# A change to a kernel

A Trainium2 kernel in raw Bass. Each change is traced through the code before it is run; then its result is given, and at the end why.

## The inputs

From the reference program:

~~~python
D_MODEL = 1024
BATCH = 1
SEQ = 128
DEPTH = 2
DEC_BATCH = 1
DEC_SEQ = 128
PAST_LEN = 128
GRID_W = 64
D_RWKV = 512
RWKV_HEAD = 64
N_RWKV_HEADS = D_RWKV // RWKV_HEAD
LORA_W = 64
LORA_A = 64
LORA_G = 128
RWKV_COLS = (D_RWKV, D_RWKV, D_RWKV, LORA_W, LORA_W, LORA_A, LORA_A, LORA_G)
D_RWKV_PROJ = 3 * D_RWKV + 2 * LORA_W + 2 * LORA_A + LORA_G
DECAY_SCALE = math.exp(-0.5)
GN_EPS = 64e-5
D_HYENA = 512
HYENA_ORDER = 2
HYENA_EMB = 33
HYENA_BANDS = (HYENA_EMB - 1) // 2
HYENA_HIDDEN = 64
HYENA_SHORT = 3
HYENA_FAST_DECAY = 0.3
HYENA_SLOW_DECAY = 1.5
HYENA_TARGET = 1e-2
D_HYENA_PROJ = (HYENA_ORDER + 1) * D_HYENA
N_BRANCH = 2
D_IN_PROJ = D_RWKV_PROJ + D_HYENA_PROJ + N_BRANCH * D_MODEL
D_FF = 2816
N_EXPERTS = 8
TOP_K = 2
D_FF_EXPERT = 1408
N_DENSE = (DEPTH + 1) // 2
N_MOE = DEPTH // 2
N_MOD = 6
DEEPNORM_ALPHA = (2 * DEPTH) ** 0.25
DEEPNORM_BETA = (8 * DEPTH) ** -0.25
LN_EPS = 1e-5
POS_BASE = 10000.0
N_KEYS = 48
~~~

The reference program's inputs, by name, type and shape:

~~~text
x_prompt: float32 [1, 128, 1024]
x_sample: float32 [1, 128, 1024]
c: float32 [1, 1024]
state_wkv: float32 [1, 2, 2, 8, 64, 64]
c_ctx: float32 [1024]
w_ada: float32 [2, 1024, 6144]
b_ada: float32 [2, 6144]
w_in: float32 [2, 1024, 5504]
rwkv_mu: float32 [2, 2, 1920]
rwkv_w0: float32 [2, 2, 512]
rwkv_w2: float32 [2, 2, 64, 512]
rwkv_a0: float32 [2, 2, 512]
rwkv_a2: float32 [2, 2, 64, 512]
rwkv_g2: float32 [2, 128, 512]
rwkv_k_k: float32 [2, 512]
rwkv_k_a: float32 [2, 512]
rwkv_r_k: float32 [2, 8, 64]
rwkv_gn_w: float32 [2, 512]
rwkv_gn_b: float32 [2, 512]
hy_conv_w: float32 [2, 3, 1536]
hy_conv_b: float32 [2, 1536]
hy_f1: float32 [2, 33, 64]
hy_fb1: float32 [2, 64]
hy_f2: float32 [2, 64, 64]
hy_fb2: float32 [2, 64]
hy_f3: float32 [2, 64, 2048]
hy_skip: float32 [2, 2, 512]
w_pa: float32 [2, 512, 1024]
w_pb: float32 [2, 512, 1024]
w_o: float32 [2, 1024, 1024]
ln_g: float32 [2, 2, 1024]
ln_b: float32 [2, 2, 1024]
ffn_w_in: float32 [1, 1024, 5632]
ffn_w_out: float32 [1, 2816, 1024]
router_w: float32 [1, 1024, 8]
router_b: float32 [1, 8]
exp_w_in: float32 [1, 8, 1024, 2816]
exp_w_out: float32 [1, 8, 1408, 1024]
~~~

## The kernel

This version passes the check below. Parts that the changes do not touch are left out, as marked.

~~~python
import math
from contextlib import ExitStack
import numpy as np
import concourse.bass as bass
from concourse import mybir
F32 = mybir.dt.float32
F32R = mybir.dt.float32r
U8 = mybir.dt.uint8
ALU = mybir.AluOpType
ACT = mybir.ActivationFunctionType
AX = mybir.AxisListType
P = 128
D = 1024
KB = D // P
T = 128
G = 2
TOK = G * T
LAYERS = 2
DR = 512
NH, HD = 8, 64
RB = 15
# ... lines 22 to 25 left out
GN_EPS = 64e-5
LN_EPS = 1e-5
ALPHA = (2 * LAYERS) ** 0.25
D_FF = 2816
FF_E = 1408
NE = 8
EMB, HID = 33, 64
# ... lines 33 to 38 stand in the diff
NREF = 2
OUTPUT = REFINE + 1 + 2 * NREF
STEPS = OUTPUT + 2
CLOCK_OF = [0, 2, 3] + list(range(5, STEPS + 2))
HALF = (CLOCK_OF[-1] + 1) // 2
FILL_TO = 19
# ... lines 45 to 50 left out
def shape_constants():
# ... lines 52 to 89 left out
    return {"c_ident": f4(np.eye(P)), "c_tri": f4(tri), "c_dft": f4(dft), "c_masks": f4(masks), "c_level": f4(level),
# ... lines 91 to 103 stand in the diff
            items += [("ht", *turned, 0), ("ht", *turned, 1), ("ht_done", *turned)]
        return items + [("affine", l, w)]
    sched += [("ht", 0, 0, 0), ("ht", 0, 0, 1), ("ht_done", 0, 0)]
# ... lines 107 to 130 stand in the diff
                    continue
                sched.append(("scan", l, b, CLOCK_OF.index(clock - b * HALF)))
                slot += 1
                sched += [item for due, item in pending if due <= slot]
# ... lines 135 to 151 stand in the diff
        sched += [("barrier",), ("sine", l, 0), ("gn", l, 0), rest[0][0], ("sine", l, 1), rest[0][1], ("gn", l, 1),
# ... lines 153 to 163 left out
        sched += norm(l, 1, (l + 1, 0) if l + 1 < LAYERS else None)
# ... lines 165 to 171 stand in the diff
        elif what == "merge":
# ... lines 173 to 176 left out
            tiles += [("gate", *a), ("up", *a)]
# ... lines 178 to 180 left out
def in_blocks(i):
    if i < 7:
        return [2 * i, 2 * i + 1]
    if i == 7:
        return [14]
    return [RB + 2 * (i - 8), RB + 2 * (i - 8) + 1]
class Steps:
    def __init__(self, engine, own):
        self.engine, self.own, self.count, self.also = engine, own, 0, []
# ... lines 190 to 192 left out
    def wait_for(self, other, value):
        self.also.append((other, value))
    def wait(self):
        if self.count:
            self.engine.wait_ge(self.own, self.count)
        for other, value in self.also:
            self.engine.wait_ge(other, value)
        self.also = []
def build(nc, A, y_prompt, y_sample, new_state):
    ctx = ExitStack()
    with ctx:
        cursor = [16512]
        def sb(name, shape, dt=F32, at=None):
            size = int(np.prod(shape[1:])) * (1 if dt == U8 else 4)
            size = (size + 31) // 32 * 32
            if at is None:
                at = cursor[0]
                cursor[0] += size
            return nc.alloc_sbuf_tensor_at(name, shape, dt, offset=at)
# ... lines 212 to 219 left out
        IDENT = sb("IDENT", [P, P])
# ... lines 221 to 235 left out
        BADT = sb("BADT", [P, LAYERS, 48])
# ... lines 237 to 245 stand in the diff
        F2 = sb("F2", [HID, HID])
# ... lines 247 to 262 left out
        RW = at(0, "RW", [P, RB, TOK])
        SGW = at(3840, "SGW", [P, 4, DR])
        VT = at(5888, "VT", [P, G, DR])
        KK = at(6912, "KK", [P, 4, TOK])
        YT = at(6912, "YT", [P, 4, TOK])
# ... lines 268 to 298 left out
        TMP = at(19968, "TMP", [P, 4, TOK])
        TMP2 = at(22016, "TMP2", [P, 4, TOK])
        TMP3 = at(18944, "TMP3", [P, 4, TOK])
        YAH = at(22016, "YAH", [P, 4, TOK], F32R)
        YAL = at(23040, "YAL", [P, 4, TOK], F32R)
        BONUS = at(4096, "BONUS", [P, 4, TOK])
        GATE = at(23040, "GATE", [P, 4, TOK])
# ... lines 306 to 313 left out
        HDT = at(24832, "HDT", [HID, 2, T])
# ... lines 315 to 339 left out
        PS = ctx.enter_context(nc.psum_tensor("PS", [P, 8, 512], F32))
        sched, tiles = schedule()
        NT = len(tiles)
        number = {t: n for n, t in enumerate(tiles)}
        def opening(tile):
            return tile[0] == "ada"
# ... lines 346 to 350 left out
        tile_done = sem("tile_done")
# ... lines 352 to 371 left out
        def tile_source(n):
# ... lines 373 to 383 left out
            elif kind in ("gate", "up"):
                half = D_FF if l % 2 == 0 else FF_E
                c = (kind == "up") * half + i * 256
                src = (A["ffn_w_in"][l // 2] if l % 2 == 0 else A["exp_w_in"][l // 2, e])[:, c:c + w]
# ... lines 388 to 405 stand in the diff
            return read_no[max(n for n, t in enumerate(tiles) if t[0] == "gate" and t[1] == l)]
        def dve_reads_through(l):
            return read_no[max(n for n, t in enumerate(tiles) if t[0] == "up" and t[1] == l)]
# ... lines 409 to 412 left out
        dve_read = sem("dve_read")
        barriers, seen = {}, 0
        for at_, item in enumerate(sched):
            barriers[at_] = seen
            seen += item[0] == "barrier"
        first_of = {}
        for at_, item in enumerate(sched):
# ... lines 420 to 425 left out
        def ev(name):
            if name not in E:
                E[name] = sem(name)
            return E[name]
# ... lines 430 to 462 left out
        def _(pool):
# ... lines 464 to 488 left out
            def keys_of(l, b):
# ... lines 490 to 511 left out
                pool.tensor_scalar(BKE[x][:, :, :], BK[x][:, :, 0, :], EX[x][:, 0, end:end + 1], None, ALU.mult)\
                    .then_inc(ev(f"ends{x}"), 1)
            def stage_wait(item):
# ... lines 515 to 523 stand in the diff
# ... lines 524 to 528 left out
                pool.tensor_tensor(YT[:, :, :], YT[:, :, :], GATE[:, :, :], ALU.mult).then_inc(ev("ya"), 1)
            for l in range(LAYERS):
                if l == 0:
                    layer_params(l)
                if l > 0:
# ... lines 534 to 540 stand in the diff
# ... lines 541 to 543 left out
                stage_wait(("scan", l, 7, STEPS - 1))
# ... lines 545 to 559 left out
        def _(pe):
            mm = pe.matmul
            def ready(n):
                if split(n):
                    pe.wait_ge(hi_ready, 4 * split_no[n] + 4)
                    pe.wait_ge(lo_ready, 4 * split_no[n] + 4)
                else:
                    pe.wait_ge(ring_in[n % RING], 16 * (n // RING + 1))
            def bank_free(n):
                old = last_in_bank[n]
# ... lines 570 to 577 stand in the diff
                work = [(b, kb) for b in range(w // P) for kb in range(k)]
                for b, kb in work[len(work) * part // parts:len(work) * (part + 1) // parts]:
# ... lines 580 to 582 left out
                    mm(out, h[:, kb, c], lo[:, kb, :], start=False, stop=False)
# ... lines 584 to 589 stand in the diff
                pe.wait_ge(ev("cond_silu"), 1)
            def bias():
# ... lines 592 to 596 left out
            def consts():
                pe.wait_ge(const_in, NCONST)
                pe.wait_ge(ev("ones_set"), 1)
# ... lines 600 to 623 stand in the diff
# ... lines 624 to 627 left out
                for kb in range(KB):
                    last = pe.transpose(PS[:, 2 + 2 * g + kb // 4, (kb % 4) * P:(kb % 4 + 1) * P],
                                        X[:, g, kb * P:(kb + 1) * P], IDENT[:, :])
# ... lines 631 to 644 stand in the diff
                        mm(PS[:, 2 + 2 * d + g, :], WLOW[q, g * T:(g + 1) * T], W2[q, :], start=True, stop=False, skip_group_check=True)
                        for b in range(4):
# ... lines 647 to 657 stand in the diff
                    for b in range(4):
                        o = (d * 4 + b) * HD
# ... lines 660 to 666 stand in the diff
                bk = [2 + 3 * x, 3 + 3 * x, 4 + 3 * x]
                four = lambda bank, s: PS[:, bank, s * T:(s + 1) * T]
                half = lambda bank, s: PS[:, bank, s * HD:(s + 1) * HD]
# ... lines 670 to 766 left out
            def head_sums(src, which, bank):
                for b in range(4):
                    last = mm(PS[:, bank + b // 2, (b % 2) * TOK:(b % 2 + 1) * TOK], HEAD[:, which, :], src[:, b, :],
                              start=True, stop=True)
# ... lines 771 to 788 stand in the diff
# ... lines 789 to 791 left out
            def filt(l, part):
                if part in (0, 1):
                    if part == 0:
# ... lines 795 to 801 stand in the diff
                else:
                    o = part - 2
# ... lines 804 to 810 stand in the diff
# ... lines 811 to 959 left out
        def _(act):
            steps = Steps(act, sem("act_steps"))
            fn = act.activation
            def make_hi(n):
# ... lines 964 to 967 left out
                if m >= 2:
                    prev = next(q for q in range(n - 1, -1, -1) if split(q) and split_no[q] == m - 2)
                    act.wait_ge(tile_done, prev + 1)
# ... lines 971 to 978 stand in the diff
                    prev = next(o for o in range(n - 1, -1, -1) if split(o) and split_no[o] == m - 2)
                    act.wait_ge(tile_done, prev + 1)
                c = slice(q * TILE // 4, (q + 1) * TILE // 4)
                fn(WH[:, m % 2, c], WRING[:, n % RING, c], ACT.Copy).then_inc(hi_ready, 1)
            def cond():
                act.dma_start(COND[0:8, :], A["c_ctx"].rearrange("(k p) -> k p", p=P)).then_inc(cond_in, 16)
                act.dma_start(COND[8:16, :], A["c"][0].rearrange("(k p) -> k p", p=P)).then_inc(cond_in, 16)
                act.dma_start(IDENT[:, :], A["c_ident"]).then_inc(cond_in, 16)
# ... lines 987 to 992 left out
# ... lines 993 to 1008 stand in the diff
# ... lines 1009 to 1011 left out
                for kb in range(4):
                    steps(fn(HTF[:, kb, t], PS[:, 2 + 2 * g, kb * P:(kb + 1) * P], ACT.Identity,
                             bias=MODT[:, l, shift + kb, g:g + 1], scale=MODT[:, l, scale + kb, g:g + 1]))
                steps.wait()
                fn(HTH[:, 0:4, t], HTF[:, 0:4, t], ACT.Copy).then_inc(ev("ht_hi"), 1)
                steps.wait_for(ev("ht_hi"), 2 * (2 * l + w) + g + 1)
                if l == 1 and w == 1 and g == 1:
                    fn(RWH[:, :, :], RW_[:, :, :], ACT.Copy).then_inc(ev("router_hi"), 1)
# ... lines 1020 to 1023 left out
# ... lines 1024 to 1033 stand in the diff
                    elif b < RB + HB:
                        c = b - RB
                        last = fn(HY[:, c, :], src, ACT.Identity, scale=PT[:, ROW_AT["cw1"] + c:ROW_AT["cw1"] + c + 1],
# ... lines 1037 to 1064 stand in the diff
                i, blk, d = l * 8 + b, b // 2, b % 2
# ... lines 1066 to 1068 left out
                if step == 0:
# ... lines 1070 to 1074 left out
                    fn(AA[x][:, :], PS[:, bk[1], 0:TOK], ACT.Tanh, bias=A0H[:, c:c + 1], scale=0.5).then_inc(ev(f"rate{x}"), 1)
# ... lines 1076 to 1082 left out
                elif FIRST_LEVEL <= step < REFINE - 1:
                    lv = step - FIRST_LEVEL
                    act.wait_ge(ev(f"update{x}"), j * LEVELS + lv + 1)
                    fn(FM[x][:, :, :], four(bk[0]), ACT.Copy).then_inc(ev(f"level{x}"), 1)
# ... lines 1087 to 1090 left out
                elif step == OUTPUT + 1:
# ... lines 1092 to 1095 left out
                    act.dma_start(new_state[0, l, d, 2 * blk:2 * blk + 2].rearrange("h v k -> v h k"), SFS[x][:, :, :])\
# ... lines 1097 to 1109 stand in the diff
            def filt(l, part):
                if part >= 2:
                    o = part - 2
                    first, third = ((4, 6), (2, 7))[o]
                    act.wait_ge(ev("spec_ps"), 2 * l + o + 1)
# ... lines 1115 to 1121 stand in the diff
                    act.wait_ge(ev("zT_ps"), 2 * (2 * l + o) + g + 1)
                    own = bank_of[number["in", l, 21, 0]]
                    bank = own if o and g else 1 - own
                    fn(ZT[:, g, :], PS[:, bank, :], ACT.Copy).then_inc(ev("zT"), 1)
# ... lines 1126 to 1204 left out
        def _(dve):
            steps = Steps(dve, sem("dve_steps"))
            tt, ts, stt = dve.tensor_tensor, dve.tensor_scalar, dve.scalar_tensor_tensor
            def param(name, b):
                return PT[:, ROW_AT[name] + b:ROW_AT[name] + b + 1]
            def make_lo(n):
# ... lines 1211 to 1213 left out
                k, w = tile_width(n)
# ... lines 1215 to 1232 stand in the diff
                for x in range(LAYERS):
# ... lines 1234 to 1238 left out
            def consts():
# ... lines 1240 to 1245 left out
            def params(l):
# ... lines 1247 to 1252 left out
                steps(ts(KAM[:, :], PT[:, ROW_AT["ka"]:ROW_AT["ka"] + 4], -0.5, 1.0, ALU.mult, ALU.add))
# ... lines 1254 to 1268 stand in the diff
                dve.wait_ge(ev("xT"), (2 * l + w) * 4 + 2 * g + 2)
# ... lines 1270 to 1277 left out
                tt(HTL[:, :, t], HTF[:, :, t], HTH[:, :, t].bitcast(F32), ALU.subtract).then_inc(ev("ht_lo"), 1)
                steps.wait_for(ev("ht_lo"), 2 * (2 * l + w) + g + 1)
                if l == 1 and w == 1 and g == 1:
                    dve.wait_ge(ev("router_hi"), 1)
                    tt(RWL[:, :, :], RW_[:, :, :], RWH[:, :, :].bitcast(F32), ALU.subtract).then_inc(ev("router_lo"), 1)
# ... lines 1283 to 1285 left out
                steps.wait()
# ... lines 1287 to 1306 stand in the diff
                            steps(last)
                    if side == 0:
                        steps.wait()
            def keys(l):
                steps.wait()
# ... lines 1312 to 1323 stand in the diff
            def wprep(l):
                steps.wait()
                dve.sem_inc(ev("glow"), 1)
# ... lines 1327 to 1334 stand in the diff
                bk = [2 + 3 * x, 3 + 3 * x, 4 + 3 * x]
                q4 = lambda m: m.rearrange("p (a t) -> p a t", a=1).broadcast_to([P, 4, T])
                flat = lambda t_: t_.rearrange("p a n -> p (a n)")
                def off_block(lv):
                    dve.wait_ge(ev(f"turned{x}"), j * LEVELS + lv + 1)
# ... lines 1340 to 1406 left out
                elif step == OUTPUT:
                    dve.wait_ge(ev(f"y_ps{x}"), j + 1)
                    src = PS[:, bk[0], 0:TOK]
                    if d == 0:
                        dve.tensor_copy(YT[:, blk, :], src).then_inc(ev(f"y_added{x}"), 1)
                    else:
                        dve.wait_ge(ev("y_added0"), j + 1)
                        tt(YT[:, blk, :], YT[:, blk, :], src, ALU.add).then_inc(ev(f"y_added{x}"), 1)
                    if b >= 6:
                        dve.wait_ge(ev(f"y_added{x}"), j + 1)
            def gn(l, part):
                two = lambda x: x.rearrange("p (a b) t -> p a (b t)", a=2)
# ... lines 1419 to 1444 stand in the diff
                x, k_ = HDT[:, 0, :], HDT[:, 1, :]
# ... lines 1446 to 1657 left out
                    {"mix": mix, "split": split_tile, "bias": bias, "consts": consts, "params": params, "col": col, "keys": keys, "key_norms": key_norms,
                     "values": values, "ht": ht, "ht_done": ht_done, "wprep": wprep, "scan": scan,
                     "gn": gn, "sine": sine, "filter": filt, "conv": conv, "merge": merge, "gates": gates,
                     "resid": resid, "affine": affine, "router": router,
                     "pair": pair, "down": down}[what](*a)
# ... lines 1663 to 1676 left out
~~~

## The check

Each version is built for the chip and then run in the instruction-level simulator with its race detector on. The run must end, and the outputs must be finite and agree with the reference within bounds. A version can fail by a data race, a semaphore race, a deadlock, NaN or inf, wrong values, a read of memory that it has not written, or a refusal by the build. The simulator fills memory that was never written with NaN and refuses most reads of bytes that still belong to an earlier tile.

## Change 1, to the kernel above

~~~diff
--- before.py
+++ after.py
@@ -33,6 +33,7 @@
 RING = 3
 ADA = 6 * D // 256
 ADA_HEAD = 2 * D // 256
+ADA_GROUPS = [(0, 0, ADA_HEAD), (0, ADA_HEAD, ADA), (1, 0, ADA_HEAD), (1, ADA_HEAD, ADA)]
 TILE = 2048
 LEVELS = 7
 FIRST_LEVEL, REFINE = 4, 4 + LEVELS
@@ -91,13 +92,17 @@
             "c_feats": f4(feats.T), "c_window": f4(np.stack([window, window_b], 1)), "c_pos": f4(pos),
             "c_head": f4(np.stack([head, head / HD], 1)),
             "c_rank": f4(np.broadcast_to(NE - np.arange(NE), (P, NE)))}
+def group_of(l, j):
+    return next(g for g, (m, first, end) in enumerate(ADA_GROUPS) if m == l and first <= j < end)
+def group_tiles(g):
+    l, first, end = ADA_GROUPS[g]
+    return [(l, j) for j in range(first, end)]
 def schedule():
     sched = [("cond",)]
     for j in range(ADA_HEAD):
-        sched.append(("ada", 0, j, 0, 2))
-        sched += [("turn", 0, j - 1), ("col", 0, j - 1)] if j else [("bias",)]
-        sched += [("ada", 0, j, 1, 2), ("row", 0, j)]
-    sched += [("turn", 0, ADA_HEAD - 1), ("col", 0, ADA_HEAD - 1), ("consts",), ("params", 0), ("barrier",)]
+        sched.append(("ada", 0, j))
+        sched += [("row", 0, j)] if j else [("row", 0, j), ("bias",)]
+    sched += [("line", 0), ("consts",), ("turn", 0), ("params", 0), ("col", 0), ("barrier",)]
     def norm(l, w, turned):
         items = [("gates", l, w), ("resid", l, w, 0), ("z", l, w, 0), ("resid", l, w, 1), ("z", l, w, 1)]
         if turned:
@@ -107,24 +112,28 @@
     for l in range(LAYERS):
         sched += [("in", l, i) for i in range(5)] + [("keys", l), ("in", l, 5), ("key_norms", l), ("in", l, 6)]
         sched += [("values", l), ("in", l, 7), ("wprep", l), ("barrier",)]
-        order, fill, pieces, needs = [], [], 8, {}
-        behind = [(l, j) for j in range(ADA_HEAD, ADA)] + [(l + 1, j) for j in range(ADA_HEAD) if l + 1 < LAYERS]
+        fill, pieces = [], 8
+        behind = [(m, j) for g in ((1, 2), (3,))[l] for m, j in group_tiles(g)]
+        gaps = ([2] * 10 + [4], [2, 1, 2, 1, 2, 1, 2, 1, 2, 1, 1])[l]
         for i in range(8, FILL_TO):
-            order.append(("in", l, i))
-            order += [("ada", m, j) for m, j in behind[len(behind) * (i - 8) // (FILL_TO - 8):len(behind) * (i - 7) // (FILL_TO - 8)]]
-        ahead = order[2:] + [("in", l, FILL_TO), ("in", l, FILL_TO + 1)]
-        for tile, second in zip(order, ahead):
-            kind, m, i = tile
-            if kind == "in":
-                fill += [(("part", m, i, p, pieces), []) for p in range(pieces)]
-                after = [(1, ("mix", m, i))]
-            else:
-                fill += [(("ada", m, i, p, 2), []) for p in range(2)]
-                after = [(1, ("line", m, i)), (3, ("turn", m, i)), (5, ("col", m, i))]
-            after += [(2 + q, ("split", tile, q)) for q in range(4) if second[0] == "in"]
-            fill[-1] = (fill[-1][0], after)
-            needs["part" if second[0] == "in" else "ada", second[1], second[2]] = [item for delay, item in after]
-        slots, slot, used, pending, split_due = 8 * STEPS, 0, 0, [], 0
+            after = {p: [] for p in range(pieces)}
+            after[3].append((1, ("mix", l, i, 0)))
+            after[7].append((1, ("mix", l, i, 1)))
+            if i + 1 < FILL_TO:
+                for q in range(4):
+                    after[4 + q].append((1, ("split", l, i + 1, q)))
+            fill += [(("part", l, i, p, pieces), after[p]) for p in range(pieces)]
+            for m, j in [behind.pop(0) for _ in range(gaps[i - 8])]:
+                g = group_of(m, j)
+                ends = [(1, ("line", g)), (4, ("turn", g)), (7, ("col", g))] if j + 1 == ADA_GROUPS[g][2] else []
+                fill.append((("ada", m, j), ends))
+        fill[-1][1].extend((2 + q, ("split", l, FILL_TO + q // 4, q % 4)) for q in range(8))
+        slots, slot, used, pending = 8 * STEPS, 0, 0, []
+        def needed(piece, item):
+            if piece[0] == "part":
+                return piece[3] == 0 and item[0] == "split"
+            g = group_of(piece[1], piece[2])
+            return item[0] in ("line", "turn", "col") and item[1] < g
         for clock in range(HALF * 9):
             for b in range(8):
                 if clock - b * HALF not in CLOCK_OF:
@@ -135,17 +144,11 @@
                 pending = [(due, item) for due, item in pending if due > slot]
                 while slot * len(fill) // slots > used:
                     piece, after = fill[used]
-                    if piece[3] == 0:
-                        early = [item for due, item in pending if item in needs.get(piece[:3], [])]
-                        sched += early
-                        pending = [entry for entry in pending if entry[1] not in early]
+                    early = [item for due, item in pending if needed(piece, item)]
+                    sched += early
+                    pending = [entry for entry in pending if entry[1] not in early]
                     sched.append(piece)
-                    for delay, item in after:
-                        due = slot + delay
-                        if item[0] == "split":
-                            due = split_due = max(due, split_due)
-                        pending.append((due, item))
-                    pending.sort(key=lambda entry: entry[0])
+                    pending = sorted(pending + [(slot + delay, item) for delay, item in after], key=lambda entry: entry[0])
                     used += 1
         sched += [item for due, item in pending]
         rest = [[("part", l, i, 0, 1), ("later", l, i)] for i in range(FILL_TO, 22)]
@@ -165,7 +168,7 @@
     sched.append(("barrier",))
     tiles = []
     for what, *a in sched:
-        if what == "in" or what in ("ada", "part") and a[2] == 0:
+        if what in ("in", "ada") or what == "part" and a[2] == 0:
             tiles.append(("ada" if what == "ada" else "in", a[0], a[1], 0))
         elif what == "conv" and a[1] == 0:
             tiles.append(("in", a[0], 21, 0))
@@ -237,9 +240,9 @@
         LNT = sb("LNT", [P, LAYERS, 4 * KB])
         FOLD = sb("FOLD", [P, KB, 2])
         MODT = sb("MODT", [P, LAYERS, 48, 2])
-        CONDP = sb("CONDP", [P, KB, 32])
-        SEL = sb("SEL", [P, 2])
-        ADAR = sb("ADAR", [P, 2, 256])
+        CONDP = sb("CONDP", [P, KB, 62])
+        SEL = sb("SEL", [P, 32])
+        ADAR = sb("ADAR", [P, 256])
         A2 = sb("A2", [P, DR])
         G2 = sb("G2", [P, DR])
         F1 = sb("F1", [EMB, HID])
@@ -388,18 +391,33 @@
             else:
                 src = (A["ffn_w_out"][l // 2] if l % 2 == 0 else A["exp_w_out"][l // 2, e])[i * 256:i * 256 + k * P, :]
             return src.rearrange("(k p) w -> p k w", p=P)
+        def in_scan(kind, i):
+            return kind == "in" and 8 <= i < FILL_TO
         reader = []
         for kind, l, i, e in tiles:
-            reader.append({"ada": "dve", "in": "act" if i >= 14 else "dve", "gate": "act", "up": "dve"}.get(kind))
+            ends = kind == "ada" and i + 1 == ADA_GROUPS[group_of(l, i)][2]
+            reader.append({"ada": "dve" if ends else None, "in": "act" if i >= 14 else "dve", "gate": "act", "up": "dve"}.get(kind))
         read_no = [sum(r == reader[n] for r in reader[:n + 1]) for n in range(NT)]
         bank_of, last_in_bank = [None] * NT, [None] * NT
         u, held = 0, {}
         for n, (kind, l, i, e) in enumerate(tiles):
-            if reader[n]:
+            if kind == "ada":
+                bank_of[n] = 1
+                last_in_bank[n] = held.get(1) if i == ADA_GROUPS[group_of(l, i)][1] else None
+            elif in_scan(kind, i):
+                bank_of[n] = 0
+                last_in_bank[n] = held.get(0)
+            elif reader[n]:
                 bank_of[n] = u % 2
                 last_in_bank[n] = held.get(u % 2)
-                held[u % 2] = n
                 u += 1
+            if reader[n]:
+                held[bank_of[n]] = n
+        def half_no(l, i):
+            return l * (FILL_TO - 8) + i - 7
+        def group_end(g):
+            l, first, end = ADA_GROUPS[g]
+            return number["ada", l, end - 1, 0]
         pairs = [t[1:] for t in tiles if t[0] == "gate"]
         pair_no = {t: u for u, t in enumerate(pairs)}
         def act_reads_through(l):
@@ -515,9 +533,9 @@
                 pool.wait_ge(act_stage, barrier_after(item))
                 pool.wait_ge(dve_stage, barrier_after(item))
             def gating(l):
-                pool.wait_ge(ev("gn_rstd"), l + 1)
-                pool.wait_ge(ev("bonus_read"), l + 1)
-                pool.wait_ge(ev("gate_copied"), l + 1)
+                pool.wait_ge(ev("gn_dve"), 5 * l + 5)
+                pool.wait_ge(ev("gn_dve"), 5 * l + 4)
+                pool.wait_ge(ev("gn_act"), 3 * l + 2)
                 steps(pool.tensor_tensor(YT[:, :, :], YT[:, :, :], TMP2[:, :, :], ALU.mult))
                 steps.wait()
                 for b in range(4):
@@ -534,7 +552,7 @@
                     pool.wait_ge(tile_done, max(n for n, t in enumerate(tiles) if t[:2] == ("down", l - 1)) + 1)
                 pool.dma_start(S0R[:, :, :, :], A["state_wkv"][0, l].rearrange("d h v k -> v d h k"))\
                     .then_inc(s0_in, 16)
-                pool.wait_ge(ev("kk_done"), l + 1)
+                pool.wait_ge(ev("kk_dve"), 3 * l + 3)
                 for x in range(2):
                     pool.memset(S0P[x][:, :, :], 0.0).then_inc(ev("zeros"), 1)
                 for x in range(2):
@@ -570,8 +588,16 @@
                 if old is not None:
                     pe.wait_ge(act_read if reader[old] == "act" else dve_read, read_no[old])
             def product(n, hi, lo, part=0, parts=1):
+                kind, l, i, e = tiles[n]
+                before = tiles[last_in_bank[n]] if last_in_bank[n] is not None else ("", 0, 0, 0)
+                halves = in_scan(kind, i) and in_scan(before[0], before[2])
                 if part == 0:
                     ready(n)
+                    if halves:
+                        pe.wait_ge(ev("half_read"), half_no(before[1], before[2]))
+                    else:
+                        bank_free(n)
+                elif halves and part == parts // 2:
                     bank_free(n)
                 k, w = tile_width(n)
                 h, s = tile_view(WH, split_no[n] % 2, n), tile_view(WL, split_no[n] % 2, n)
@@ -584,6 +610,8 @@
                     last = mm(out, s[:, kb, c], hi[:, kb, :], start=False, stop=kb == k - 1)
                 if part == parts - 1:
                     last.then_inc(tile_done, 1)
+                elif in_scan(kind, i) and part == parts // 2 - 1:
+                    last.then_inc(ev("half_done"), 1)
             def cond():
                 pe.wait_ge(cond_in, NCOND)
                 pe.transpose(PS[:, 2, 0:16], COND[:, :], IDENT[0:16, 0:16]).then_inc(ev("start_ps"), 1)
@@ -600,24 +628,26 @@
             def params(l):
                 pe.wait_ge(param_in, NPARAM * (l + 1))
                 pe.transpose(PS[:, 3, 0:NROW], PROW[:, :], IDENT[0:NROW, 0:NROW]).then_inc(ev("paramT"), 1)
-            def ada(l, j, part, parts):
+            def ada(l, j):
                 n = number["ada", l, j, 0]
-                if part == 0:
-                    ready(n)
+                ready(n)
+                m, first, end = ADA_GROUPS[group_of(l, j)]
+                if j == first:
                     bank_free(n)
                 w = tile_view(WRING, n % RING, n)
-                for kb in range(KB * part // parts, KB * (part + 1) // parts):
+                at_ = 30 - 2 * (j - first)
+                for kb in range(KB):
                     strip = slice(32 * (kb % 4), 32 * (kb % 4) + 32)
-                    last = mm(PS[strip, bank_of[n], 0:256], CONDP[:, kb, :], w[:, kb, :], start=kb < 4, stop=kb >= 4)
-                if part == parts - 1:
-                    last.then_inc(tile_done, 1)
-            def turn(l, j):
-                n = number["ada", l, j, 0]
-                pe.wait_ge(ev("ada_row"), l * ADA + j + 1)
-                if l == 0 and j == 0:
+                    last = mm(PS[strip, bank_of[n], 0:256], CONDP[:, kb, at_:at_ + 32], w[:, kb, :],
+                              start=j == first and kb < 4, stop=j + 1 == end and kb >= 4, skip_group_check=True)
+                last.then_inc(tile_done, 1)
+            def turn(g):
+                n = group_end(g)
+                pe.wait_ge(ev("ada_row"), g + 1)
+                if g == 0:
                     pe.wait_ge(ev("sel_set"), 1)
                 for b in range(2):
-                    last = mm(PS[:, bank_of[n], 256 + 2 * b:258 + 2 * b], ADAR[:, j % 2, b * P:(b + 1) * P], SEL[:, :],
+                    last = mm(PS[:, bank_of[n], 256 + 32 * b:288 + 32 * b], ADAR[:, b * P:(b + 1) * P], SEL[:, :],
                               start=True, stop=True)
                 last.then_inc(ev("ada_turn"), 1)
             def ht(l, w, g):
@@ -631,14 +661,14 @@
                     if kb % 4 == 3:
                         last.then_inc(ev("xT"), 1)
             def key_norms(l):
-                pe.wait_ge(ev("kk_sq"), l + 1)
+                pe.wait_ge(ev("kk_dve"), 3 * l + 1)
                 for b in range(4):
                     last = mm(PS[:, 2 + b // 2, (b % 2) * TOK:(b % 2 + 1) * TOK], HEAD[:, 0, :], TMP[:, b, :],
                               start=True, stop=True)
                 last.then_inc(ev("kk_norm"), 1)
             def wprep(l):
                 pe.wait_ge(ev("wlow"), l + 1)
-                pe.wait_ge(ev("kk_max"), l + 1)
+                pe.wait_ge(ev("kk_dve"), 3 * l + 2)
                 for d in range(2):
                     for g in range(G):
                         q = slice(HD * d, HD * d + HD)
@@ -647,11 +677,11 @@
                             w0 = ROW_AT["w0"] + d * 4 + b
                             last = mm(PS[:, 2 + 2 * d + g, b * P:(b + 1) * P], PT[:, w0:w0 + 1].broadcast_to([P, P]),
                                       IDENT[:, :], start=False, stop=True, skip_group_check=True)
-                        last.then_inc(ev("w_pre"), 1)
+                        last.then_inc(ev("wprep_ps"), 1)
                 for g in range(G):
                     for b in range(4):
                         last = pe.transpose(PS[:, 6 + g, b * P:(b + 1) * P], RW[:, 8 + b, g * T:(g + 1) * T], IDENT[:, :])
-                    last.then_inc(ev("vT"), 1)
+                    last.then_inc(ev("wprep_ps"), 1)
                 pe.wait_ge(s0_in, 16 * (l + 1))
                 pe.wait_ge(ev("sgw"), 4 * l + 3)
                 for d in range(2):
@@ -660,7 +690,7 @@
                         last = pe.transpose(PS[:, 4, o:o + HD],
                                             S0R[:, d, 2 * b:2 * b + 2, :].rearrange("v h k -> v (h k)"),
                                             IDENT[0:HD, 0:HD])
-                last.then_inc(ev("s0T"), 1)
+                last.then_inc(ev("wprep_ps"), 1)
             def scan(l, b, step):
                 i, blk, d = l * 8 + b, b // 2, b % 2
                 j, x = l * 4 + blk, d
@@ -771,18 +801,18 @@
                 return last
             def gn(l, part):
                 if part == 0:
-                    head_sums(YT, 1, 2).then_inc(ev("gn_mean"), 1)
+                    head_sums(YT, 1, 2).then_inc(ev("gn_ps"), 1)
                     for b in range(4):
                         last = mm(PS[:, 6 + b // 2, (b % 2) * TOK:(b % 2 + 1) * TOK], G2[:, b * P:(b + 1) * P], GLOW,
                                   start=True, stop=True)
-                    last.then_inc(ev("gn_gate"), 1)
+                    last.then_inc(ev("gn_ps"), 1)
                 elif part == 1:
-                    pe.wait_ge(ev("gn_sq"), l + 1)
-                    head_sums(TMP, 1, 2).then_inc(ev("gn_var"), 1)
+                    pe.wait_ge(ev("gn_act"), 3 * l + 1)
+                    head_sums(TMP, 1, 2).then_inc(ev("gn_ps"), 1)
                 elif part == 2:
-                    pe.wait_ge(ev("gate_copied"), l + 1)
-                    pe.wait_ge(ev("rk_prod"), l + 1)
-                    head_sums(TMP3, 0, 6).then_inc(ev("gn_bonus"), 1)
+                    pe.wait_ge(ev("gn_act"), 3 * l + 2)
+                    pe.wait_ge(ev("gn_dve"), 5 * l + 2)
+                    head_sums(TMP3, 0, 6).then_inc(ev("gn_ps"), 1)
             def sine(l, part):
                 if part == 0:
                     mm(PS[0:HID, 4, 0:T], F1[:, :], FEATS[:, :], start=True, stop=True).then_inc(ev("sines_ps"), 1)
@@ -795,7 +825,7 @@
                         pe.wait_ge(f3_in, 32 * (l + 1))
                         pe.wait_ge(ev("sines_done"), 2 * l + 2)
                     else:
-                        pe.wait_ge(ev("gn_eps"), l + 1)
+                        pe.wait_ge(ev("gn_dve"), 5 * l + 3)
                     for q in range(2):
                         last = mm(PS[:, (4 if part == 0 else 2) + q, :], HD1[:, 1, :], F3[:, 2 * part + q, :], start=True, stop=True)
                     last.then_inc(ev("filt_ps"), 1)
@@ -804,7 +834,7 @@
                     first, third = ((4, 6), (2, 7))[o]
                     pe.wait_ge(ev("filt"), 2 * l + o + 1)
                     if o == 0:
-                        pe.wait_ge(ev("bonus_read"), l + 1)
+                        pe.wait_ge(ev("gn_dve"), 5 * l + 4)
                     mm(PS[:, first, :], DFT[:, 0, :], HS[:, 2 * o, :], start=True, stop=True)
                     mm(PS[:, first + 1, :], DFT[:, 1, :], HS[:, 2 * o, :], start=True, stop=True)
                     mm(PS[:, third, :], DFT[:, 2, :], HS[:, 2 * o + 1, :], start=True, stop=True)\
@@ -971,8 +1001,8 @@
                 k, w = tile_width(n)
                 for c in (slice(0, k * w // 2), slice(k * w // 2, k * w)):
                     fn(WH[:, m % 2, c], WRING[:, n % RING, c], ACT.Copy).then_inc(hi_ready, 2)
-            def split_tile(tile, q):
-                n = number[(*tile, 0)] + 2
+            def split_tile(l, i, q):
+                n = number["in", l, i, 0]
                 m = split_no[n]
                 if q == 0:
                     act.wait_ge(ring_in[n % RING], 16 * (n // RING + 1))
@@ -993,16 +1023,15 @@
                 act.dma_start(X[:, 1, :], A["x_sample"][0]).then_inc(x_in, 16)
                 act.wait_ge(ev("start_ps"), 1)
                 act.wait_ge(ev("cond_zeros"), 1)
-                fn(CONDP[:, :, 0:2], PS[:, 2, 0:16].rearrange("p (g k) -> p k g", g=G), ACT.Silu).then_inc(ev("cond_silu"), 1)
+                fn(CONDP[:, :, 30:32], PS[:, 2, 0:16].rearrange("p (g k) -> p k g", g=G), ACT.Silu).then_inc(ev("cond_silu"), 1)
             def row(l, j):
                 make_hi(number["ada", l, j, 0] + 2)
-                line(l, j)
-            def line(l, j):
-                n = number["ada", l, j, 0]
+            def line(g):
+                n = group_end(g)
                 act.wait_ge(tile_done, n + 1)
-                if l * ADA + j >= 2:
-                    act.wait_ge(ev("ada_turn"), l * ADA + j - 1)
-                fn(ADAR[:, j % 2, :], PS[:, bank_of[n], 0:256], ACT.Copy).then_inc(ev("ada_row"), 1)
+                if g:
+                    act.wait_ge(ev("ada_turn"), g)
+                fn(ADAR[:, :], PS[:, bank_of[n], 0:256], ACT.Copy).then_inc(ev("ada_row"), 1)
             def mod_columns(l, w):
                 return 3 * w * 8, (3 * w + 1) * 8
             def ht(l, w, g):
@@ -1024,10 +1053,15 @@
             def mixed(l, i):
                 make_hi(number["in", l, i, 0] + 2)
                 mix(l, i)
-            def mix(l, i):
+            def mix(l, i, half=None):
                 n = number["in", l, i, 0]
-                act.wait_ge(tile_done, n + 1)
+                if half == 0:
+                    act.wait_ge(ev("half_done"), half_no(l, i))
+                else:
+                    act.wait_ge(tile_done, n + 1)
                 for x, b in enumerate(in_blocks(i)):
+                    if half is not None and x != half:
+                        continue
                     src = PS[:, bank_of[n], x * TOK:(x + 1) * TOK]
                     if b < RB:
                         last = fn(RW[:, b, :], src, ACT.Identity, scale=CEN[:, b:b + 1])
@@ -1037,28 +1071,35 @@
                                   bias=PT[:, ROW_AT["cb"] + c:ROW_AT["cb"] + c + 1])
                     else:
                         last = fn(SG[:, b - RB - HB, :], src, ACT.Sigmoid)
-                if i < 14:
+                if half == 0:
+                    if i < 14:
+                        last.then_inc(ev("half_center"), 1)
+                        steps.wait_for(ev("half_center"), l * 6 + i - 7)
+                    else:
+                        last.then_inc(ev("half_read"), 1)
+                        steps.wait_for(ev("half_read"), half_no(l, i))
+                elif i < 14:
                     last.then_inc(ev("center"), 1)
                     steps.wait_for(ev("center"), l * 14 + i + 1)
                 else:
                     last.then_inc(act_read, 1)
                     steps.wait_for(act_read, read_no[n])
             def key_norms(l):
-                act.wait_ge(ev("kk_max"), l + 1)
+                act.wait_ge(ev("kk_dve"), 3 * l + 2)
                 fn(TMP2[:, :, :], TMP2[:, :, :], ACT.Sqrt).then_inc(ev("kk_root"), 1)
                 steps.wait_for(ev("kk_root"), l + 1)
             def wprep(l):
                 act.wait_ge(ev("values"), l + 1)
                 fn(WLOW, WLOW, ACT.Tanh).then_inc(ev("wlow"), 1)
                 for x in range(4):
-                    act.wait_ge(ev("w_pre"), l * 4 + x + 1)
+                    act.wait_ge(ev("wprep_ps"), l * 7 + x + 1)
                     fn(SGW[:, x, :], PS[:, 2 + x, :], ACT.Sigmoid).then_inc(ev("sgw"), 1)
                 for g in range(G):
-                    act.wait_ge(ev("vT"), l * 2 + g + 1)
+                    act.wait_ge(ev("wprep_ps"), l * 7 + 5 + g)
                     steps(fn(VT[:, g, :], PS[:, 6 + g, :], ACT.Copy))
                 act.wait_ge(ev("glow"), l + 1)
                 steps(fn(GLOW, GLOW, ACT.Sigmoid))
-                act.wait_ge(ev("s0T"), l + 1)
+                act.wait_ge(ev("wprep_ps"), l * 7 + 7)
                 steps(fn(S0T[:, :, :], PS[:, 4, :].rearrange("p (a b) -> p a b", a=8), ACT.Copy))
                 act.wait_ge(ev("sgw"), 4 * (l + 1))
             def scan(l, b, step):
@@ -1097,13 +1138,13 @@
                         .then_inc(ev(f"state_out{x}"), 16)
             def gn(l, part):
                 if part == 0:
-                    act.wait_ge(ev("gn_cent"), l + 1)
-                    fn(TMP[:, :, :], YT[:, :, :], ACT.Square).then_inc(ev("gn_sq"), 1)
-                    act.wait_ge(ev("gn_gate"), l + 1)
-                    fn(GATE[:, :, :].rearrange("p (a b) t -> p a (b t)", a=2), PS[:, 6:8, :], ACT.Copy).then_inc(ev("gate_copied"), 1)
+                    act.wait_ge(ev("gn_dve"), 5 * l + 1)
+                    fn(TMP[:, :, :], YT[:, :, :], ACT.Square).then_inc(ev("gn_act"), 1)
+                    act.wait_ge(ev("gn_ps"), 4 * l + 2)
+                    fn(GATE[:, :, :].rearrange("p (a b) t -> p a (b t)", a=2), PS[:, 6:8, :], ACT.Copy).then_inc(ev("gn_act"), 1)
                 elif part == 1:
-                    act.wait_ge(ev("gn_eps"), l + 1)
-                    fn(TMP2[:, :, :], TMP2[:, :, :], ACT.Sqrt).then_inc(ev("gn_root"), 1)
+                    act.wait_ge(ev("gn_dve"), 5 * l + 3)
+                    fn(TMP2[:, :, :], TMP2[:, :, :], ACT.Sqrt).then_inc(ev("gn_act"), 1)
             def sine(l, part):
                 act.wait_ge(ev("sines_arg"), 2 * l + part + 1)
                 fn(HD1[:, part, :], HDT[:, 0, :], ACT.Sin).then_inc(ev("sines_done"), 1)
@@ -1115,7 +1156,7 @@
                     fn(KF[:, o, 0:2, :], PS[:, first:first + 2, :], ACT.Copy).then_inc(ev("kf"), 1)
                     fn(KF[:, o, 2, :], PS[:, third, :], ACT.Copy).then_inc(ev("kf"), 1)
             def first_turn(l):
-                act.wait_ge(ev("gn_bonus"), l + 1)
+                act.wait_ge(ev("gn_ps"), 4 * l + 4)
                 copy_z(l, 0)
             def copy_z(l, o):
                 for g in range(G):
@@ -1215,18 +1256,18 @@
                 for x, c in enumerate((slice(0, k * w // 2), slice(k * w // 2, k * w))):
                     dve.wait_ge(hi_ready, 4 * m + 2 * x + 2)
                     tt(WL[:, m % 2, c], WRING[:, n % RING, c], WH[:, m % 2, c].bitcast(F32), ALU.subtract).then_inc(lo_ready, 2)
-            def split_tile(tile, q):
-                n = number[(*tile, 0)] + 2
+            def split_tile(l, i, q):
+                n = number["in", l, i, 0]
                 m = split_no[n]
                 dve.wait_ge(hi_ready, 4 * m + q + 1)
                 c = slice(q * TILE // 4, (q + 1) * TILE // 4)
                 tt(WL[:, m % 2, c], WRING[:, n % RING, c], WH[:, m % 2, c].bitcast(F32), ALU.subtract).then_inc(lo_ready, 1)
             def bias():
                 dve.wait_ge(cond_in, NCOND)
-                steps(tt(SEL[:, :], IDENT[:, 0:2], IDENT[:, 32:34], ALU.add))
+                steps(tt(SEL[:, :], IDENT[:, 0:32], IDENT[:, 32:64], ALU.add))
                 for c in (64, 96):
                     steps.wait()
-                    steps(tt(SEL[:, :], SEL[:, :], IDENT[:, c:c + 2], ALU.add))
+                    steps(tt(SEL[:, :], SEL[:, :], IDENT[:, c:c + 32], ALU.add))
                 steps.wait()
                 dve.sem_inc(ev("sel_set"), 1)
                 dve.wait_ge(ev("start_ps"), 2)
@@ -1254,15 +1295,21 @@
                 steps(ts(A0H[:, :], PT[:, ROW_AT["a0"]:ROW_AT["a0"] + 8], 0.5, None, ALU.mult))
                 steps.wait()
                 steps(ts(CEN[:, :], CEN[:, :], -1.0, 1.0, ALU.mult, ALU.add))
-            def col(l, j):
-                n = number["ada", l, j, 0]
-                dve.wait_ge(ev("ada_turn"), l * ADA + j + 1)
-                c = slice(2 * j, 2 * j + 2)
-                bias = BADT[:, l, c].rearrange("p (b a) -> p b a", a=1).broadcast_to([P, 2, 2])
-                if j == 0:
-                    steps.wait()
-                tt(MODT[:, l, c, :], PS[:, bank_of[n], 256:260].rearrange("p (b c) -> p b c", c=2), bias, ALU.add)\
-                    .then_inc(dve_read, 1)
+            def col(g):
+                n = group_end(g)
+                l, first, end = ADA_GROUPS[g]
+                dve.wait_ge(ev("ada_turn"), g + 1)
+                if g == 0:
+                    steps.wait()
+                k_ = end - first
+                for b in range(2):
+                    bias = BADT[:, l, 2 * first:2 * end].rearrange("p (t b a) -> p b t a", b=2, a=1)[:, b].broadcast_to([P, k_, 2])
+                    out = MODT[:, l, 2 * first:2 * end, :].rearrange("p (t b) c -> p b t c", b=2)[:, b]
+                    turned = PS[:, bank_of[n], 256 + 32 * b:256 + 32 * b + 2 * k_].rearrange("p (t c) -> p t c", c=2)
+                    last = tt(out, turned, bias, ALU.add)
+                    if b == 0:
+                        steps(last)
+                last.then_inc(dve_read, 1)
                 steps.wait_for(dve_read, read_no[n])
             def ht(l, w, g):
                 shift, scale = 3 * w * KB, (3 * w + 1) * KB
@@ -1287,20 +1334,27 @@
             def mixed(l, i):
                 make_lo(number["in", l, i, 0] + 2)
                 mix(l, i)
-            def mix(l, i):
+            def mix(l, i, half=None):
                 n = number["in", l, i, 0]
                 if i >= 14:
                     return
-                dve.wait_ge(ev("center"), l * 14 + i + 1)
+                if half == 0:
+                    dve.wait_ge(ev("half_center"), l * 6 + i - 7)
+                else:
+                    dve.wait_ge(ev("center"), l * 14 + i + 1)
+                blocks = [(x, b) for x, b in enumerate(in_blocks(i)) if half in (None, x)]
                 for side in range(2):
-                    for x, b in enumerate(in_blocks(i)):
+                    for x, b in blocks:
                         src = PS[:, bank_of[n], x * TOK:(x + 1) * TOK].rearrange("p (g t) -> p g t", g=G)
                         dst = RW[:, b, :] if b < RB else HY[:, b - RB, :]
                         dst = dst.rearrange("p (g t) -> p g t", g=G)
                         o, s = (dst[:, :, 1:T], src[:, :, 0:T - 1]) if side == 0 else (dst[:, :, 0:T - 1], src[:, :, 1:T])
                         c = b + side * (RB + HB)
                         last = stt(o, s, PT[:, c:c + 1], o, ALU.mult, ALU.add)
-                        if side == 1 and x == len(in_blocks(i)) - 1:
+                        if side == 1 and half == 0:
+                            last.then_inc(ev("half_read"), 1)
+                            steps.wait_for(ev("half_read"), half_no(l, i))
+                        elif side == 1 and (x, b) == blocks[-1]:
                             last.then_inc(dve_read, 1)
                             steps.wait_for(dve_read, read_no[n])
                         else:
@@ -1312,12 +1366,12 @@
                 for b in range(4):
                     steps(ts(KK[:, b, :], RW[:, 4 + b, :], param("kk", b), None, ALU.mult))
                 steps.wait()
-                tt(TMP[:, :, :], KK[:, :, :], KK[:, :, :], ALU.mult).then_inc(ev("kk_sq"), 1)
+                tt(TMP[:, :, :], KK[:, :, :], KK[:, :, :], ALU.mult).then_inc(ev("kk_dve"), 1)
             def key_norms(l):
                 dve.wait_ge(ev("kk_norm"), l + 1)
                 ts(TMP2[:, :, :].rearrange("p (a b) t -> p a (b t)", a=2), PS[:, 2:4, :], 1e-24, None, ALU.max)\
-                    .then_inc(ev("kk_max"), 1)
-                steps.wait_for(ev("kk_max"), l + 1)
+                    .then_inc(ev("kk_dve"), 1)
+                steps.wait_for(ev("kk_dve"), 3 * l + 2)
             def values(l):
                 steps.wait()
                 dve.sem_inc(ev("values"), 1)
@@ -1327,8 +1381,8 @@
                 dve.wait_ge(ev("kk_root"), l + 1)
                 steps(dve.reciprocal(TMP2[:, :, :], TMP2[:, :, :]))
                 steps.wait()
-                tt(KK[:, :, :], KK[:, :, :], TMP2[:, :, :], ALU.mult).then_inc(ev("kk_done"), 1)
-                steps.wait_for(ev("kk_done"), l + 1)
+                tt(KK[:, :, :], KK[:, :, :], TMP2[:, :, :], ALU.mult).then_inc(ev("kk_dve"), 1)
+                steps.wait_for(ev("kk_dve"), 3 * l + 3)
             def scan(l, b, step):
                 i, blk, d = l * 8 + b, b // 2, b % 2
                 j, x = l * 4 + blk, d
@@ -1419,26 +1473,26 @@
                 if part == 0:
                     for x in range(2):
                         dve.wait_ge(ev(f"state_out{x}"), 16 * 4 * (l + 1))
-                    dve.wait_ge(ev("gn_mean"), l + 1)
-                    tt(two(YT[:, :, :]), two(YT[:, :, :]), PS[:, 2:4, :], ALU.subtract).then_inc(ev("gn_cent"), 1)
+                    dve.wait_ge(ev("gn_ps"), 4 * l + 1)
+                    tt(two(YT[:, :, :]), two(YT[:, :, :]), PS[:, 2:4, :], ALU.subtract).then_inc(ev("gn_dve"), 1)
                     steps(tt(TMP3[:, :, :], RW[:, 0:4, :], KS, ALU.mult))
                     steps.wait()
                     for b in range(4):
                         last = ts(TMP3[:, b, :], TMP3[:, b, :], param("rk", b), 0.5, ALU.mult, ALU.mult)
                         if b < 3:
                             steps(last)
-                    last.then_inc(ev("rk_prod"), 1)
-                    steps.wait_for(ev("rk_prod"), l + 1)
+                    last.then_inc(ev("gn_dve"), 1)
+                    steps.wait_for(ev("gn_dve"), 5 * l + 2)
                 elif part == 1:
-                    dve.wait_ge(ev("gn_var"), l + 1)
-                    ts(two(TMP2[:, :, :]), PS[:, 2:4, :], GN_EPS, None, ALU.add).then_inc(ev("gn_eps"), 1)
+                    dve.wait_ge(ev("gn_ps"), 4 * l + 3)
+                    ts(two(TMP2[:, :, :]), PS[:, 2:4, :], GN_EPS, None, ALU.add).then_inc(ev("gn_dve"), 1)
                 elif part == 2:
-                    dve.wait_ge(ev("gn_bonus"), l + 1)
-                    steps.wait()
-                    tt(two(BONUS[:, :, :]), PS[:, 6:8, :], two(RW[:, 8:12, :]), ALU.mult).then_inc(ev("bonus_read"), 1)
+                    dve.wait_ge(ev("gn_ps"), 4 * l + 4)
+                    steps.wait()
+                    tt(two(BONUS[:, :, :]), PS[:, 6:8, :], two(RW[:, 8:12, :]), ALU.mult).then_inc(ev("gn_dve"), 1)
                 elif part == 3:
-                    dve.wait_ge(ev("gn_root"), l + 1)
-                    dve.reciprocal(TMP2[:, :, :], TMP2[:, :, :]).then_inc(ev("gn_rstd"), 1)
+                    dve.wait_ge(ev("gn_act"), 3 * l + 3)
+                    dve.reciprocal(TMP2[:, :, :], TMP2[:, :, :]).then_inc(ev("gn_dve"), 1)
             def sine_argument(bank, c, mark):
                 big, two_pi = 12582912.0, 2 * math.pi
                 hi_part = 6.28125
~~~

### Trace

1. Hunks in order.
 - `ADA_GROUPS`, `group_of`, `group_tiles`: four groups of modulation tiles.
 - `schedule`: opening order, fill with `gaps`, half `mix`, later `line/turn/col`.
 - Tile list: ada always enters.
 - SBUF: `CONDP` 62 wide, `SEL` 32 wide, `ADAR` single.
 - `reader`/`bank_of`: ada on bank 1, scan "in" tiles on bank 0; `half_no`, `group_end`.
 - Pool: `gn_dve` and `gn_act` in `gating`, and `kk_dve` in the layer loop, replace single names.
 - PE: `product` halves with `half_read`/`half_done`; `ada`, `turn` per group; `wprep_ps`, `gn_ps`.
 - ACT: `split_tile`, `line`, half `mix`, renamed waits.
 - DVE: `split_tile`, `SEL` sum, `col`, half `mix`, renamed increments.

2. Group and gap counts. ADA = 24 and ADA_HEAD = 8, so the groups have 8, 16, 8 and 16 tiles. Layer 0 puts 16+8 = 24 behind, and `[2]*10+[4]` sums to 24. Layer 1 puts 16, and its list sums to 16. Both lists have 11 entries for i = 8..18. The counts close.

3. Accumulation over a group. `at_ = 30 - 2 * (j - first)` runs 30, 28, ..., 0 for 16 tiles; the last slice is 0:32 and the first 30:62, inside 62. Data in 30:32 lands on rows 2t, 2t+1 of each strip. `start=j == first and kb < 4` clears each quadrant once, and later tiles add zeros to other rows. Could another start on bank 1 fall inside a group? Scan tiles use bank 0, scan uses 2..7, and `needed` forces line/turn/col of an older group ahead of a newer group's ada. None is seen. The zero fill of `CONDP` stands in omitted lines; ACT waits on `cond_zeros` before writing 30:32.

4. Turn and column. `SEL` sums `IDENT` at 0, 32, 64 and 96, so row p has its one at p % 32; the product sums the four strips into 32 columns. The outputs 256:288 and 288:320 fit the bank. `col` reads `2*k_` = 16 or 32 of them, and bias and output both have shape [P, k_, 2]. `line` waits for `ada_turn >= g` before overwriting `ADAR`. This closes.

5. Read counts. Does `dve_read` rise in tile order although `col` comes 7 slots late? Group 1 ends after i = 15 and groups 2 and 3 after i = 18. Tiles with i >= 14 are read by ACT, so no DVE read stands between a group end and its `col`. The order matches `read_no`.

6. Splits and the ring. Tile 8 is split by `mixed(l, 6)`, whose number + 2 is tile 8. Tile 9 comes from `after[4 + q]` of tile 8, and 19 and 20 from the extension of `fill[-1]`. With two ada tiles between, tile 9 shares ring slot with tile 8, which the split has already copied out. With four, tile 19 shares with the second ada tile, run before the split is issued. There is no cycle here.

7. Merged semaphores. `kk_dve`: square 1, max 2, done 3 per layer, all DVE. `wprep_ps`: 4 + 2 + 1 = 7, all PE, with waits at x+1, 5+g, 7. `gn_ps`: mean, gate, variance, bonus are 1..4. `gn_act`: square, gate, root are 1..3. `gn_dve`: centre, product, eps, bonus, reciprocal are 1..5 if part 2 precedes part 3, whose schedule line is left out. Each has one producing engine, and the printed waits match the numbers.

8. `half_read` has two producers: DVE for i = 8..13 (1..6), ACT for 14..18 (7..11). Can ACT post 7 before DVE posts 6? ACT waits `half_done >= 7`; PE posts that only after part 0 of tile 14, which waited `half_read >= half_no(l, 13)` = 6. They are ordered. `half_center` runs 1..6 and 7..12.

9. The half protocol in bank 0. With 8 parts over 16 (b, kb) items, parts 0..3 write b = 0 into columns 0:256 and parts 4..7 write b = 1 into 256:512 of the same bank. Bytes: part 0 of tile 9 waits `half_read` for tile 8's half 0, and part 4 waits `bank_free` for half 1. No bytes are overwritten before their read, and the second `start` clears bits only, after b = 0 is complete.

10. Does anything keep the engines apart within the bank? After part 3 of tile 8, `last.then_inc(ev("half_done"), 1)` releases ACT, whose `mix(l, 8, 0)` reads `PS[:, 0, 0:256]` on all 128 partitions. PE's part 4 waits only on `bank_free(n)` when `halves` holds, and for tile 8 not even that. So PE may write columns 256:512 of bank 0 while ACT, then DVE, reads 0:256. The pair is unordered. The Trainium skill's PSUM page says a TensorE write and a ScalarE or VectorE access to one bank and quadrant at once collide, disjoint columns included, without arbitration.

11. Can the schedule hide it? `slots` is 8*18 = 144 and layer 0's `fill` has 88+24 = 112 entries, so part 4 follows part 3 by one or two slots and the mix is due one slot later. They lie side by side, and PE's scan waits are not waits for the mix. At the tile change, the `half_read` wait of part 0 of tile 9 is for half 0 only; that half 1 of tile 8 has been read by then follows from `ready(n)`, since ACT and DVE issue the last split of tile 9 behind their half 1 `mix` of tile 8. ACT's half 1 waits for `tile_done`, not directly for DVE's half 0. Before the change, tiles took alternate banks, ACT began after `tile_done`, DVE after the single `center`, and PE reused a bank only after `bank_free`; that kept one engine per bank.

12. Space. `CONDP` grows 960 bytes, `SEL` 96, `ADAR` shrinks 1024: net +32 bytes. The total cannot be formed, and the growth is small.

13. Weighing. Grouping, counts, splits and semaphore numbering hold in the printed lines. The fault that stands is bank 0 shared by PE writes and ACT/DVE reads with no semaphore between them; it first occurs at tile 8 of layer 0. Byte ranges are disjoint, so it matters only if bank conflicts are checked at bank level, which the chip's rule supports. The forecast is a PSUM bank conflict, with a pass possible if only bytes are compared.

Verdict before the run: it fails with a data race (chance of passing: 42 in 100).

### Result

The version failed with a data race.

~~~text
PsumBankConflict: PSUM bank conflict (core 0): Activation READ(PS) and the earlier PE WRITE(PS) both use PSUM bank 0, partitions 0-31, and nothing orders them: the earlier instruction is PE instruction #564 and engine Activation is only synchronized with PE instructions through #558.
Prior Instruction I-1714 :  PE Matmult out=[dt.float32@PS_set+256:[[4096, 128], [1, 256]]] in=[dt.float32r@HTH_50_set+256:[[2048, 128], [1, 256]], dt.float32r@WL_90_set+384:[[4096, 128], [1, 128]]] start_tensor_calc=False stop_tensor_calc=False tile_size=(128, 128) tile_position=(0, 0) 
Current Instruction I-14406 : ACT Activation wait:S[half_done]>=1 out=[dt.float32@HY_99_set:[[3072, 128], [1, 256]]] in=[dt.float32@PS_set:[[4096, 128], [1, 256]], dt.float32@PT_65_set+66:[[122, 128], [1, 1]], dt.float32@PT_65_set+54:[[122, 128], [1, 1]], 0] func=ActivationFunctionType.Identity  update:S[half_center]++1
~~~

## Trying a fix

Step 10 found it. PE #564, printed as I-1714, writes columns 256 on of bank 0, while I-14406 reads columns 0:256 after `half_done>=1`, with ACT synchronized only through #558. `product` must hold the second half for `half_read`; at the tile change `bank_free(n)` moves to part 0.

~~~diff
--- before.py
+++ after.py
@@ -590,14 +590,9 @@
             def product(n, hi, lo, part=0, parts=1):
                 kind, l, i, e = tiles[n]
-                before = tiles[last_in_bank[n]] if last_in_bank[n] is not None else ("", 0, 0, 0)
-                halves = in_scan(kind, i) and in_scan(before[0], before[2])
                 if part == 0:
                     ready(n)
-                    if halves:
-                        pe.wait_ge(ev("half_read"), half_no(before[1], before[2]))
-                    else:
-                        bank_free(n)
-                elif halves and part == parts // 2:
                     bank_free(n)
+                elif in_scan(kind, i) and part == parts // 2:
+                    pe.wait_ge(ev("half_read"), half_no(l, i))
                 k, w = tile_width(n)
                 h, s = tile_view(WH, split_no[n] % 2, n), tile_view(WL, split_no[n] % 2, n)
~~~

PE now enters part 4 only after the readers of half 0, and part 0 only after those of half 1. With that, ACT's half 1 also follows DVE's half 0 through `tile_done`. With 112 or 104 pieces over 144 slots, at most one piece falls in a slot, so each half `mix` precedes the next part in the schedule and the new waits close no cycle. Counts and SBUF stay unchanged. Left-out lines, the new bank parity and faults not yet reached remain the risk. Chance of passing: 80 in 100.

The patched version passed the check.

The pass confirms that `half_read` before part 4 and `bank_free(n)` at part 0 order bank 0 and close no cycle; the patched version was not run on a chip. This cures the fault. Groups, semaphores and half hand-over stay, but PE's writing of one half no longer overlaps the reading of the other. The printed code shows no further place to mend. No run tested the two waits apart.

## Why change 1 failed

The Trainium skill's PSUM page decides the case: two engines on one bank and quadrant at once collide, disjoint columns included. On a chip this gives PSUM_COLLISION and wrong read data if the accesses overlap in time (not run), so the harm is real. Before the change ACT waited for `tile_done`, DVE for `center`, and PE for `bank_free(n)` at part 0, with alternating banks.

The trace in hindsight. The forecast was right, and step 10 decided it by the true pair.

Step 11's numbers hold: `LEVELS = 7` gives REFINE 11, OUTPUT 16 and STEPS 18, so `slots` is 144, and 11*8 + 24 = 112. Its account of the order before the change describes the "in" tiles; for the ada tiles the hand-over went through `ada_row` and `ada_turn`, which also kept one engine per bank.

Step 13's "a pass possible if only bytes are compared" is settled: the checker works by bank and partitions. Step 7's order of gn parts 2 and 3 rested on left-out lines; the patched version leaves that order alone and passes.

To carry over. When a change lets any two of TensorE, ScalarE and VectorE access one PSUM bank, check that a semaphore orders them by bank and quadrant, reads against reads included, since disjoint columns do not separate the accesses.
